# A change to a kernel

A Trainium2 kernel in raw Bass. Each change is traced through the code before it is run; then its result is given, and at the end why.

## The inputs

From the reference program:

~~~python
D_MODEL = 1024
BATCH = 1
SEQ = 1024
DEPTH = 1
CHUNK = 64
N_MEM = 256
EPS = 1e-6
GLA_HEADS = 4
GLA_DK = 64
GLA_DV = 128
GLA_WIDTH = GLA_HEADS * GLA_DV
GLA_KW = GLA_HEADS * GLA_DK
GATE_RANK = 16
GATE_TAU = 16.0
SG_WIDTH = D_MODEL - GLA_WIDTH
SG_GROUPS = 4
SG_GROUP_CH = SG_WIDTH // SG_GROUPS
SG_BLOCK = 128
X_HEADS = 4
X_HEAD_DIM = D_MODEL // X_HEADS
D_FF = -(-8 * D_MODEL // (3 * 256)) * 256
OFF_Q = 0
OFF_K = OFF_Q + GLA_KW
OFF_V = OFF_K + GLA_KW
OFF_G = OFF_V + GLA_WIDTH
OFF_A = OFF_G + GLA_WIDTH
OFF_U = OFF_A + GATE_RANK
OFF_SV = OFF_U + SG_WIDTH
D_IN = OFF_SV + SG_WIDTH
kernel_name = "hybrid_gla_gmlp_memxattn_sandwich"
_drawn_inputs = setup_inputs
def setup_inputs(seed: int = 0) -> dict:
    key = jax.random.key(seed)
    ks = jax.random.split(key, 24)
    L = DEPTH
    def w(k, shape, fan_in):
        return jax.random.normal(k, shape, jnp.float32) * (fan_in ** -0.5)
    def gain(k, shape):
        return 1.0 + 0.02 * jax.random.normal(k, shape, jnp.float32)
    def small(k, shape):
        return 0.02 * jax.random.normal(k, shape, jnp.float32)
    return {
        "x": jax.random.normal(ks[0], (BATCH, SEQ, D_MODEL), jnp.float32),
        "mem": jax.random.normal(ks[1], (BATCH, N_MEM, D_MODEL), jnp.float32),
        "norm_mix_pre": gain(ks[2], (L, D_MODEL)),
        "w_in": w(ks[3], (L, D_MODEL, D_IN), D_MODEL),
        "w_gate_up": w(ks[4], (L, GATE_RANK, GLA_KW), GATE_RANK),
        "b_gate": 0.5 + 0.1 * jax.random.normal(ks[5], (L, GLA_KW), jnp.float32),
        "gla_onorm": gain(ks[6], (L, GLA_WIDTH)),
        "sg_ln_g": gain(ks[7], (L, SG_WIDTH)),
        "sg_ln_b": small(ks[8], (L, SG_WIDTH)),
        "w_spatial": 0.5 * w(ks[9], (L, SG_GROUPS, SG_BLOCK, SG_BLOCK), SG_BLOCK),
        "b_spatial": gain(ks[10], (L, SG_GROUPS, SG_BLOCK)),
        "w_out": w(ks[11], (L, GLA_WIDTH + SG_WIDTH, D_MODEL), GLA_WIDTH + SG_WIDTH),
        "norm_mix_post": gain(ks[12], (L, D_MODEL)),
        "norm_x_pre": gain(ks[13], (L, D_MODEL)),
        "norm_mem": gain(ks[14], (L, D_MODEL)),
        "w_xq": w(ks[15], (L, D_MODEL, D_MODEL), D_MODEL),
        "w_xkv": w(ks[16], (L, D_MODEL, 2 * D_MODEL), D_MODEL),
        "w_xo": w(ks[17], (L, D_MODEL, D_MODEL), D_MODEL),
        "norm_x_post": gain(ks[18], (L, D_MODEL)),
        "norm_ffn_pre": gain(ks[19], (L, D_MODEL)),
        "w_ffn_gu": w(ks[20], (L, D_MODEL, 2 * D_FF), D_MODEL),
        "w_ffn_down": w(ks[21], (L, D_FF, D_MODEL), D_FF),
        "norm_ffn_post": gain(ks[22], (L, D_MODEL)),
    }
def setup_inputs(seed=0):
    import zlib
    import numpy as np
    out = dict(_drawn_inputs(seed))
    spreads = {}
    factors = {'gla_onorm': 5.458,
     'sg_ln_g': 8.0,
     'sg_ln_b': 8.0,
     'b_spatial': 5.197,
     'norm_mix_post': 3.613,
     'norm_x_pre': 4.205,
     'norm_mem': 2.992,
     'norm_x_post': 13.821,
     'norm_ffn_pre': 11.247,
     'norm_ffn_post': 22.961}
    for name, (base, spread) in spreads.items():
        noise = np.random.default_rng([zlib.crc32(name.encode()), seed]).standard_normal(out[name].shape)
        drawn = base * np.exp(spread * noise) if base else spread * noise
        out[name] = __import__('jax').numpy.asarray(drawn.astype(out[name].dtype))
    for name, factor in factors.items():
        out[name] = (out[name] * factor).astype(out[name].dtype)
    return out
~~~

## The kernel

This version passes the check below. Parts that the changes do not touch are left out, as marked.

~~~python
from contextlib import ExitStack
import concourse.bass as bass
from concourse import mybir
F32 = mybir.dt.float32
F32R = mybir.dt.float32r
ACT = mybir.ActivationFunctionType
ALU = mybir.AluOpType
AX = mybir.AxisListType
P = 128
EPS = 1e-6
CHUNK = 64
HEADS = 4
DK, DV = 64, 128
RANK = 16
GATE_TAU = 16.0
# ... lines 16 to 18 left out
def build(nc, x, x_t, mem, mem_t, w_in, w_a, w_gate_up, b_gate, sg_ln_g, sg_ln_b,
          w_spatial, w_out, norm_mix_post, w_xq, w_xkv,
          w_xo, norm_x_post, norm_ffn_pre, w_ffn_gu, w_ffn_down, norm_ffn_post, out):
    _, T, D = x.shape
    NM = mem.shape[1]
    KT, TT, MT = D // P, T // P, NM // P
    CW = 512
    GW = HEADS * DV
    KW = HEADS * DK
# ... lines 28 to 40 left out
    t_dram = [{name: nc.dram_tensor(f"block_{st}_{name}", [2, P, 2 * CW], F32, kind="Internal").ap()
# ... lines 42 to 86 left out
    STEPS = []
# ... lines 88 to 154 left out
        at = {("xq", 1): [("xq", 0, j) for j in (0, 2, 4, 6)],
              ("xv", 0): [("xq", 1, j) for j in (1, 2, 4, 5)]}.get((name, b))
# ... lines 157 to 186 left out
    with ctx:
        base = (nc.sbuf_base + 63) // 64 * 64
        K = 1024
        at = {}
# ... lines 191 to 197 left out
        def place(name, shape, dt, offset):
            return nc.alloc_sbuf_tensor_at(name, shape, dt, offset=offset)
        def little(name, shape, dt=F32):
            size = 4
            for s in shape[1:]:
                size *= s
            o = small[0]
            small[0] += (size + 31) // 32 * 32
            assert small[0] <= nc.sbuf_usable_end, small[0] - nc.sbuf_usable_end
            return place(name, shape, dt, o)
# ... lines 208 to 212 left out
        raw_act = place("raw_act", [P, KT, T], F32, at["act_hi"])
        memT_raw = place("memT_raw", [P, KT, NM], F32, at["act_hi"])
        xT_raw = place("xT_raw", [P, KT, T], F32, at["act_lo"])
# ... lines 216 to 220 left out
        wo_raw = place("wo_raw", [P, KT, CW], F32, at["w_lo"] + 16 * K)
        b_at = [(at["raw"], at["raw"] + 4 * K), (at["raw"] + 8 * K, at["gain"]),
                (at["w_lo"], at["w_lo"] + 4 * K), (at["w_lo"] + 8 * K, at["w_lo"] + 12 * K)]
# ... lines 224 to 226 left out
        s_at = {"s1": at["w_lo"] + 16 * K, "s2": at["w_hi"] + 16 * K, "s3": at["w_hi"]}
        s_hi = {n: place(n + "_hi", [P, 4, CW], F32R, o)[:, :, :] for n, o in s_at.items()}
        s_lo = {n: place(n + "_lo", [P, 4, CW], F32R, o + 8 * K)[:, :, :] for n, o in s_at.items()}
        s_raw = {n: place(n + "_raw", [P, 4, CW], F32, o + 8 * K)[:, :, :] for n, o in s_at.items()}
# ... lines 231 to 234 left out
        kv_lo = place("kv_lo", [P, 2 * KT, NM], F32R, at["resid"] + 16 * K)
        half = place("half", [P, TT, CW], F32, at["half"])
        memT_hi = place("memT_hi", [P, KT, NM], F32R, at["half"])
        memT_lo = place("memT_lo", [P, KT, NM], F32R, at["half"] + 8 * K)
# ... lines 239 to 245 stand in the diff
        stage = place("stage", [P, 3, CW], F32, at["gain"])
        stage_a = [place(f"stage_a{i}", [P, CW], F32, at["act_hi"] + (24 + 2 * i) * K) for i in range(3)]
        a_rows = place("a_rows", [P, 2, P], F32, at["spare"])
        stage_b = place("stage_b", [P, 3, CW], F32, at["half"] + 8 * K)
        wa_hi, wa_lo = (w[:, CNO[("qk", 0)] % 2, :, KW - RANK:KW] for w in (w_hi, w_lo))
        wsT = little("wsT", [P, HEADS, P])
        ident = little("ident", [P, P])
# ... lines 253 to 258 stand in the diff
        NVEC = sum(w for _, w in VECTORS)
        mem_first = place("mem_first", [P, NVEC + 4 * NM], F32, at["columns"])
        columns = mem_first[:, 0:NVEC]
        assert 4 * NVEC == at["act_hi"] - at["columns"]
# ... lines 263 to 270 left out
        mhalf = little("mhalf", [P, 4])
        ss = little("ss", [P, 2, 4])
        ssh = little("ssh", [P, TT])
        var = little("var", [P, 4])
        rstd = little("rstd", [P, 4, 4])
        mem_rstd, x_rstd, x_eps = little("mem_rstd", [P, MT]), little("x_rstd", [P, TT]), little("x_eps", [P, TT])
        bn = little("bn", [P, 6])
        mv = little("mv", [P, 2, 2])
        top = little("top", [P, 2, 2])
        den = little("den", [P, 2, 2])
        wraw = [[place("wraw0", [P, 2, CW], F32, at["raw"]), place("wraw1", [P, 2, CW], F32, at["raw"] + 4 * K)],
                [place("wraw2", [P, 2, CW], F32, at["resid"] + 16 * K), place("wraw3", [P, 2, CW], F32, at["tok"])]]
        gain_pre = place("gain_pre", [P, D], F32, at["raw"] + 8 * K)
        t2 = [place(f"t2_{i}", [P, CW], F32, at["gain"] + 2 * i * K) for i in range(2)]
# ... lines 285 to 340 left out
        ps = ctx.enter_context(nc.psum_tensor("ps", [P, 8, CW], F32))
# ... lines 342 to 355 left out
        def z_psum(t):
            return ps[:, (Z, O)[t % 2], 0:KW]
# ... lines 358 to 366 left out
        def sem(name):
            return ctx.enter_context(nc.semaphore(name))
        raw_landed = [sem(f"raw_landed{i}") for i in range(NRAW_DEEP)]
        gu_landed = [raw_landed[2 * i:2 * i + 2] for i in range(3)]
        small_landed, part_landed = sem("small_landed"), sem("part_landed")
# ... lines 372 to 375 left out
        consts = sem("consts")
# ... lines 377 to 381 left out
        ws_landed, ws_ready = sem("ws_landed"), sem("ws_ready")
        hi_split, lo_split = sem("hi_split"), sem("lo_split")
        squared, rstd_ready, xh_ready = sem("squared"), sem("rstd_ready"), sem("xh_ready")
        tr_done, tr_hi, tr_lo, tr_lower = sem("tr_done"), sem("tr_hi"), sem("tr_lo"), sem("tr_lower")
# ... lines 386 to 391 stand in the diff
        u_done, state_ready, o_done, gla_ready = (sem("u_done"), sem("state_ready"), sem("o_done"),
                                                  sem("gla_ready"))
        bn_ready, ln_ready, sg_done, mix_ready = sem("bn_ready"), sem("ln_ready"), sem("sg_done"), sem("mix_ready")
        b_landed, b_hi_done, b_lo_done = [sem(f"b_landed{i}") for i in range(4)], sem("b_hi_done"), sem("b_lo_done")
# ... lines 396 to 437 left out
        def bank(n, w=CW):
            return ps[:, n % MM_BANKS, 0:w]
# ... lines 440 to 498 left out
        def _(sp):
# ... lines 500 to 522 left out
            def block_in(q):
# ... lines 524 to 528 left out
                if name in ("p1", "p2", "p3"):
                    src = w_in[v + {"p1": 0, "p2": 2, "p3": 6}[name] + h]
                else:
                    t = {"p6": "t2", "p5": "t1", "p7": "t3", "p4": "t4"}[name]
                    sp.wait_ge(t_summed, 128 * st + {"t1": 48, "t2": 80, "t3": 96, "t4": 128}[t])
                    src = t_dram[st][t][h]
                sp.dma_start(b_raw[q % 4][:, :, :], src.rearrange("p (k n) -> p k n", k=2)).then_inc(b_landed[q % 4], 16)
# ... lines 536 to 674 left out
        def _(pool):
            own = [0]
            def link(ins):
                own[0] += 1
                ins.then_inc(pool_own, 1)
                pool.wait_ge(pool_own, own[0])
# ... lines 681 to 684 left out
            pool.memset(wg[:, :], 0.0).then_inc(pool_own, 1)
            own[0] = 5
            pool.wait_ge(pool_own, 5)
            pool.affine_select(out=ident[:, :], in_=ident[:, :], compare_op=ALU.not_equal, fill=1.0,
                               base=0, pattern=[[-1, P]], channel_multiplier=1).then_inc(consts, 1)
            link(pool.affine_select(out=later[:, :], in_=later[:, :], compare_op=ALU.is_gt, fill=0.0,
                                    base=0, pattern=[[-1, P]], channel_multiplier=1))
            pool.memset(later[CHUNK:P, 0:CHUNK], 0.0).then_inc(consts, 1)
            pool.memset(inchunk[0:CHUNK, 0:1], 1.0).then_inc(consts, 1)
            pool.memset(inchunk[CHUNK:P, 1:2], 1.0).then_inc(consts, 1)
            pool.wait_ge(consts, 4)
            def rstd_of(job):
# ... lines 697 to 701 left out
                else:
                    pool.wait_ge(squared, squares(job))
                    s = squares(job) - 1
                    if kind == "gla":
                        n = 4
                        link(pool.tensor_scalar(var[:, 0:4], ss[:, s % 2, 0:4], x_eps[:, t:t + 1], None, ALU.add))
                    else:
# ... lines 709 to 713 left out
                        link(pool.tensor_scalar(var[:, 0:1], ss[:, s % 2, 0:1], other, EPS,
# ... lines 715 to 719 left out
                elif kind == "x":
                    dst = x_rstd[:, t:t + 1]
                    link(pool.tensor_scalar(x_eps[:, t:t + 1], var[:, 0:1], EPS, None, ALU.mult))
# ... lines 723 to 725 left out
            def store(n):
# ... lines 727 to 729 left out
                    pool.wait_ge(free_act, free_count(SNO["xo", b, r], "act"))
                else:
                    pool.wait_ge(free_dve, free_count(SNO["xq", b, r], "dve"))
                pool.dma_start((o_dram if o else s_dram)[4 * b + r // 2][:, r % 2 * CW:(r % 2 + 1) * CW],
# ... lines 734 to 740 stand in the diff
                return ap.rearrange("j p n -> p j n")
            def block_sum(st, r):
                t, v = t_dram[st], (4, 12)[st]
                b11, b21, b12, b22 = (w_in[v + o:v + o + 2] for o in (0, 2, 4, 6))
                dst, src, add = (("t1", b11, False), ("t3", b22, False), ("t1", b12, True), ("t2", t["t1"], False),
# ... lines 746 to 748 left out
                if add:
                    pool.dma_start(rows(t[dst]), rows(src), accum_op=ALU.add).then_inc(t_summed, 16)
                else:
                    pool.dma_start(rows(t[dst]), rows(src)).then_inc(t_summed, 16)
            for n in range(len(STEPS)):
                if n == X_SUMMED:
                    for no in range(9):
# ... lines 756 to 762 stand in the diff
                for t in X_SQUARE.get(n, ()):
                    rstd_of(("x", t))
                if n in at_step:
                    store(at_step[n])
            pool.wait_ge(squared, squares(("x", 7)))
            pool.memset(state[:, 1, 1, :, :], 0.0).then_inc(consts, 1)
            pool.wait_ge(consts, 7)
# ... lines 770 to 777 left out
            pool.tensor_tensor(out=s_raw["s3"], in0=s_raw["s3"], in1=s_tmp["s3"],
                               op=ALU.subtract).then_inc(s3_made, 1)
# ... lines 780 to 794 left out
            for i in range(FT):
# ... lines 796 to 818 left out
                pool.tensor_tensor(out=s2b, in0=p5, in1=r11, op=ALU.subtract).then_inc(pool_sums, 1)
# ... lines 820 to 822 left out
                pool.tensor_tensor(out=s4b, in0=u2, in1=s2b, op=ALU.subtract).then_inc(pool_sums, 1)
# ... lines 824 to 833 left out
        def _(act):
            own = [0]
            def link(ins):
                own[0] += 1
                ins.then_inc(act_own, 1)
                act.wait_ge(act_own, own[0])
# ... lines 840 to 856 left out
            def in_square(g):
# ... lines 858 to 860 left out
                if kind == "mem" or t + 2 < TT:
                    u = t if kind == "mem" else t + 2
                    act.dma_start(tok[:, t % 2, :], xd[u]).then_inc(tok_landed[t % 2], 16)
            def tr_evac(g):
# ... lines 865 to 869 left out
                if g[0] == "xn3":
# ... lines 871 to 874 left out
                    if t < 4:
                        act.wait_ge(x_back[t], 32)
                        halves = ps[:, b0:b0 + 2, :].rearrange("p b (k n) -> p k b n", k=KT)
                        nc.scalar.activation(resid[:, t, :].rearrange("p (k b n) -> p k b n", k=KT, b=2), halves,
                                             ACT.Copy).then_inc(x_raw, 1)
                        nc.scalar.activation(act_hi[:, :, cols].rearrange("p k (b n) -> p k b n", b=2), halves,
                                             ACT.Copy).then_inc(tr_hi, 2)
                    else:
                        act.wait_ge(x_back[t], 32)
                        nc.scalar.activation(resid[:, t, 0:CW].rearrange("p (a n) -> p a n", a=4), both[:, 0:4, :],
                                             ACT.Copy).then_inc(tr_hi, 1)
# ... lines 886 to 888 left out
                        nc.scalar.activation(act_hi[:, 4:8, cols], both[:, 4:8, :], ACT.Copy).then_inc(tr_hi, 1)
                    return
                for b in range(2):
                    nc.scalar.activation(tr_target(g, b, True), tr_bank(g, b), ACT.Copy).then_inc(tr_hi, 1)
# ... lines 893 to 896 left out
            def gate(t):
                act.wait_ge(z_read, t + 1)
                zt = resid[:, t, 0:KW]
# ... lines 900 to 902 left out
            def evac(n):
                kind, b, t = STEPS[n]
                if kind in ("xk", "xv"):
                    act.wait_ge(mm_done, n + 1)
                    f = 4 * b + t + (KT if kind == "xv" else 0)
                    nc.scalar.activation(kv_hi[:, f, :], bank(n, NM), ACT.Copy).then_inc(kv_hi_done, 1)
                elif kind == "xo":
# ... lines 910 to 915 left out
                    nc.scalar.activation(stage_of(m), bank(n), ACT.Copy,
                                         scale=mem_rstd[:, t % MT:t % MT + 1]).then_inc(free_act, 1)
                elif kind == "k":
                    act.wait_ge(mm_done, n + 1)
                    if t == 0:
                        act.wait_ge(consts, 6)
# ... lines 922 to 929 stand in the diff
                        gate(t - 2)
                elif kind in ("vg", "su"):
                    block_evac(n, int(kind == "su"), BLOCKS[b], t)
                elif kind in ("wo", "o"):
                    act.wait_ge(mm_done, n + 1)
                    if b == 0:
                        act.wait_ge(xx_act, 24)
                        m = y_first(kind, t)
                        nc.scalar.activation(JUNK, bank(n), ACT.Square, scale=D ** -0.5,
                                             accum_out=ssh[:, t:t + 1]).then_inc(y_squared, 1)
                        act.wait_ge(y_squared, m)
                    else:
                        square((kind + "_y", t), [bank(n)])
                elif kind == "s":
                    act.wait_ge(top_ready, 8 * b + t + 1)
                    dst = half[:, t, :] if b == 0 else tok[:, t % 2, 0:CW]
                    if b == 1 and t >= 2:
                        act.wait_ge(tr_done, TRNO["probs", t - 2] + 1)
                    for h in range(2):
                        ins = nc.scalar.activation(dst[:, h * NM:(h + 1) * NM], bank(n)[:, h * NM:(h + 1) * NM],
                                                   ACT.Exp, bias=top[:, t % 2, h:h + 1], scale=XD ** -0.5,
# ... lines 951 to 955 left out
            def block_evac(n, st, name, i):
# ... lines 957 to 961 left out
                if name == "p1":
# ... lines 963 to 967 left out
                    nc.scalar.activation(half[:, i, :], ps[:, i, :], ACT.Copy, scale=lo).then_inc(xx_act, 1)
                    if st == 0 and i < 2:
                        gate(TT - 2 + i)
                elif name == "p6":
                    act.wait_ge(gla_ready if st else kdec_ready, i + 1)
                    nc.scalar.activation(resid[:, i, cs], ps[:, i, :], ACT.Copy, scale=lo).then_inc(xx_act, 1)
                elif name == "p5":
                    act.wait_ge(gla_ready if st else kdec_ready, 5 + i)
                    nc.scalar.activation(resid[:, 4 + i, cs], rolling(i), ACT.Copy, scale=up).then_inc(rl_act, 1)
                else:
                    if st:
                        act.wait_ge(u_done, 5 + i)
                    nc.scalar.activation(half[:, 4 + i, :], ps[:, i, :], ACT.Gelu_apprx_tanh if st else ACT.Copy,
                                         scale=up).then_inc(xx_act, 1)
            def block_finish(st, name, i):
# ... lines 983 to 991 left out
                elif name == "p7":
                    act.wait_ge(xx_dve, 4 * st + i + 1)
                    v = resid[:, 4 + i, cs]
                    nc.scalar.activation(v, v, ACT.Gelu_apprx_tanh if st else ACT.Silu, scale=-1.0).then_inc(
                        u_ready if st else g_ready, 1)
            def suffix(t):
                act.wait_ge(suf_done, t + 1)
                b = suf_psum(t)
                nc.scalar.activation(resid[:, t, KW:2 * KW], ps[:, b, 0:KW], ACT.Exp,
                                     scale=1.0 / GATE_TAU).then_inc(act_own, 1)
                nc.scalar.activation(decay[:, t, :], ps[:, b, KW:KW + 4], ACT.Exp,
                                     scale=1.0 / GATE_TAU).then_inc(suf_read, 1)
                own[0] += 1
            def readout(t):
# ... lines 1006 to 1010 left out
                nc.scalar.activation(resid[:, t, CW:D].rearrange("p (a b n) -> p b a n", a=2, b=2),
                                     ps[:, U:O + 1, 2 * P:2 * P + 2 * DV].rearrange("p b (a n) -> p b a n", a=2),
                                     ACT.Copy).then_inc(o_read, 1)
                act.wait_ge(o_read, t + 1)
                square(("gla", t), [o_row(t, h) for h in range(HEADS)], spare[:, :])
            def block_split(q):
# ... lines 1017 to 1023 left out
                nc.scalar.activation(b_hi[q % 4][:, :, :], b_raw[q % 4][:, :, :], ACT.Copy).then_inc(b_hi_done, 1)
            def s1_scale():
                act.wait_ge(xt_landed[0], 48)
                for k in range(4):
                    v = s_tmp["s1"][:, k, :]
                    nc.scalar.activation(v, v, ACT.Copy, scale=pre["mix"][:, 4 + k:5 + k]).then_inc(s1_scaled, 1)
            def s_split(name):
                if name == "s3":
                    act.wait_ge(s3_made, 1)
                    for k in range(4):
                        nc.scalar.activation(s_hi[name][:, k, :], s_raw[name][:, k, :], ACT.Copy,
                                             scale=pre["mix"][:, k:k + 1]).then_inc(s_hi_done, 1)
                    return
                act.wait_ge(s_made, 4 * S_NO[name] + 4)
                nc.scalar.activation(s_hi[name], s_raw[name], ACT.Copy).then_inc(s_hi_done, 1)
# ... lines 1039 to 1041 left out
            def ring_in(n):
# ... lines 1043 to 1051 left out
                nc.scalar.activation(w_hi[:, 1, n % RING, :], b_of(kind, i), ACT.Copy).then_inc(ring_hi, 1)
            def pair_in(n):
# ... lines 1054 to 1061 left out
                nc.scalar.activation(pair_at(m, True), pairs[n % 4], ACT.Copy).then_inc(ring_hi, 2)
            def sum1_in(t):
                act.wait_ge(s1_sum, t - 3)
                act.wait_ge(resid_ready, TT + (4 if t < 7 else 8))
                nc.scalar.activation(sums12_hi[:, t - 4, 0:4, :], resid[:, t, 0:CW].rearrange("p (a n) -> p a n", a=4),
                                     ACT.Copy).then_inc(s1_hi, 1)
            def sum2_in(t):
                act.wait_ge(s2_sum, t - 3)
                nc.scalar.activation(sums12_hi[:, t - 4, 4:8, :], resid[:, t, CW:D].rearrange("p (a n) -> p a n", a=4),
                                     ACT.Copy).then_inc(s2_hi, 1)
# ... lines 1072 to 1110 left out
            def xt_split(k):
# ... lines 1112 to 1119 left out
                nc.scalar.activation(act_hi[:, k, :], xT_raw[:, k, :], ACT.Copy,
                                     scale=pre["mix"][:, k:k + 1]).then_inc(xt_hi, 1)
            nc.scalar.preload_act_table_set("natural_log_exp_and_others")
            for h in range(2):
                act.wait_ge(mem_landed[h], 16)
                for k in ((0, 1), (4, 5, 6, 7))[h]:
                    nc.scalar.activation(memT_hi[:, k, :], mem_raw(k), ACT.Copy,
                                         scale=pre["mem"][:, k:k + 1]).then_inc(mem_hi, 1)
# ... lines 1128 to 1228 left out
        def _(dve):
            own = [0]
            def link(ins):
                own[0] += 1
                ins.then_inc(dve_own, 1)
                dve.wait_ge(dve_own, own[0])
            def xh(g):
# ... lines 1236 to 1239 left out
                src = resid[:, t, :]
# ... lines 1241 to 1244 left out
                if kind == "xn3":
                    dve.wait_ge(gains_landed, 80)
                    nc.vector.scalar_tensor_tensor(out=tok[:, t % 2, :], in0=src, scalar=r, in1=gain_pre[:, :],
                                                   op0=ALU.mult, op1=ALU.mult).then_inc(xh_ready, 1)
                    return
                nc.vector.tensor_scalar(tok[:, t % 2, :], src, r, None, ALU.mult).then_inc(xh_ready, 1)
            def tr_evac(g):
                n = TRNO[g]
                if g[0] == "xn3":
# ... lines 1254 to 1257 left out
                    if t < 4:
                        dve.wait_ge(tr_hi, 2 * n + 2)
                        hi, lo = (w[:, :, cols].rearrange("p k (b n) -> p k b n", b=2) for w in (act_hi, act_lo))
                        nc.vector.tensor_tensor(lo, ps[:, b0:b0 + 2, :].rearrange("p b (k n) -> p k b n", k=KT),
                                                hi.bitcast(F32), ALU.subtract).then_inc(tr_lo, 2)
# ... lines 1263 to 1270 left out
                    nc.vector.tensor_tensor(a[:, 0:4, :], a[:, 0:4, :], both[:, 0:4, :],
                                            ALU.subtract).then_inc(dve_own, 1)
# ... lines 1273 to 1278 left out
                    nc.vector.tensor_tensor(b[:, 4:8, :], both[:, 4:8, :], a[:, 0:4, :],
                                            ALU.subtract).then_inc(s2_sum, 1)
# ... lines 1281 to 1284 left out
                    nc.vector.tensor_tensor(act_lo[:, 4:8, cols], both[:, 4:8, :],
                                            act_hi[:, 4:8, cols].bitcast(F32), ALU.subtract).then_inc(tr_lo, 2)
                    dve.wait_ge(s2_sum, t - 3)
                    nc.vector.tensor_tensor(a[:, 4:8, :], a[:, 4:8, :], b[:, 4:8, :],
                                            ALU.subtract).then_inc(s4_sum, 1)
                    return
                for b in range(2):
                    dve.wait_ge(tr_hi, 2 * n + b + 1)
                    nc.vector.tensor_tensor(tr_target(g, b, False), tr_bank(g, b),
                                            tr_target(g, b, True).bitcast(F32), ALU.subtract).then_inc(tr_lo, 1)
# ... lines 1295 to 1312 left out
            def gate_rows(t):
# ... lines 1314 to 1316 left out
                nc.vector.tensor_copy(aT[:, t * P:(t + 1) * P], a_psum(t)).then_inc(a_ready, 1)
            def gate(t):
                dve.wait_ge(z_done, t + 1)
                zm, za = resid[:, t, KW:2 * KW], resid[:, t, 0:KW]
                link(nc.vector.tensor_scalar(zm, z_psum(t), 0.0, None, ALU.min))
                nc.vector.scalar_tensor_tensor(out=za, in0=zm, scalar=2.0, in1=z_psum(t),
                                               op0=ALU.mult, op1=ALU.subtract).then_inc(z_read, 1)
                dve.wait_ge(gate_l, t + 1)
                nc.vector.tensor_tensor(za, zm, za, ALU.subtract).then_inc(loga_ready, 1)
            def evac(n):
                kind, b, t = STEPS[n]
                if kind in ("xk", "xv"):
                    f = 4 * b + t + (KT if kind == "xv" else 0)
                    dve.wait_ge(kv_hi_done, f + 1)
                    nc.vector.tensor_tensor(kv_lo[:, f, :], bank(n, NM), kv_hi[:, f, :].bitcast(F32),
                                            ALU.subtract).then_inc(free_dve, 1)
                elif kind == "xq":
# ... lines 1334 to 1338 left out
                    nc.vector.tensor_tensor(stage_of(m), bank(n), mem_rows, ALU.mult).then_inc(free_dve, 1)
                elif kind == "q":
                    pair, hf = 1 - t // 2, t % 2
                    dve.wait_ge(mm_done, n + 1)
                    o = CW + KW + pair * P
                    nc.vector.tensor_scalar(resid[:, 4 * hf:4 * hf + 4, o:o + P],
# ... lines 1345 to 1350 stand in the diff
                        gate(t - 2)
                elif kind in ("vg", "su"):
                    block_add(n, int(kind == "su"), BLOCKS[b], t)
                    if kind == "vg" and b == 0 and t < 2:
# ... lines 1355 to 1357 left out
                elif kind in ("wo", "o"):
# ... lines 1359 to 1369 left out
                    if b == 0:
                        nc.vector.tensor_tensor(dst, bank(n), gain[:, 0:CW], ALU.mult).then_inc(free_dve, 1)
                    else:
                        nc.vector.tensor_tensor(spare[:, :], bank(n), gain[:, CW:D], ALU.mult).then_inc(free_dve, 1)
                        dve.wait_ge(free_dve, free_count(n, "dve"))
                        return lambda: residual(kind, t)
                elif kind == "s":
# ... lines 1377 to 1381 left out
                    nc.vector.tensor_scalar(top[:, t % 2, :], top[:, t % 2, :], -(XD ** -0.5), None,
                                            ALU.mult).then_inc(top_ready, 1)
# ... lines 1384 to 1397 left out
            def block_add(n, st, name, i):
# ... lines 1399 to 1403 left out
                if name == "p2":
                    dve.wait_ge(xx_act, 12 * st + i + 1)
                    v = half[:, i, :]
                    nc.vector.scalar_tensor_tensor(out=v, in0=rolling(i), scalar=lo, in1=v,
                                                   op0=ALU.mult, op1=ALU.add).then_inc(rl_dve, 1)
                    return
                if name == "p7":
                    dve.wait_ge(rl_act, 4 * st + i + 1)
                    v = resid[:, 4 + i, cs]
                    nc.vector.scalar_tensor_tensor(out=v, in0=ps[:, i, :], scalar=up, in1=v,
                                                   op0=ALU.mult, op1=ALU.subtract).then_inc(xx_dve, 1)
                    return
                v = resid[:, i, cs]
                if name == "p5":
                    dve.wait_ge(rl_act, 4 * st + i + 1)
                    dve.wait_ge(xx_act, 12 * st + 4 + i + 1)
                    nc.vector.scalar_tensor_tensor(out=v, in0=rolling(i), scalar=lo, in1=v,
                                                   op0=ALU.mult, op1=ALU.subtract).then_inc(rl_dve, 1)
                    return
                dve.wait_ge(rl_dve, 12 * st + 4 + i + 1)
                nc.vector.scalar_tensor_tensor(out=v, in0=rolling(i), scalar=lo, in1=v,
                                               op0=ALU.mult, op1=ALU.add).then_inc(rl_dve, 1)
            def decayed_keys(t):
# ... lines 1427 to 1429 left out
                nc.vector.tensor_tensor(kk, kk, resid[:, t, KW:2 * KW], ALU.mult).then_inc(kdec_ready, 1)
# ... lines 1431 to 1473 left out
            def block_split(q):
                dve.wait_ge(b_hi_done, q + 1)
                nc.vector.tensor_tensor(b_lo[q % 4][:, :, :], b_raw[q % 4][:, :, :], b_hi[q % 4][:, :, :].bitcast(F32),
                                        ALU.subtract).then_inc(b_lo_done, 1)
# ... lines 1478 to 1526 left out
            def ring_out(n):
                kind, i = SEQ[n]
                dve.wait_ge(ring_hi, n + 1)
                nc.vector.tensor_tensor(w_lo[:, 1, n % RING, :], b_of(kind, i),
                                        w_hi[:, 1, n % RING, :].bitcast(F32), ALU.subtract).then_inc(ring_lo, 1)
            def pair_out(n):
                m = ORDER[n]
                dve.wait_ge(ring_hi, NPROD + 2 * n + 2)
                nc.vector.tensor_tensor(pair_at(m, False), pairs[n % 4], pair_at(m, True).bitcast(F32),
                                        ALU.subtract).then_inc(ring_lo, 2)
            def sum1_out(t):
                up = slice(t * P, (t + 1) * P)
                dve.wait_ge(s1_hi, t - 3)
                nc.vector.tensor_tensor(act_hi[:, 0:4, up], resid[:, t, 0:CW].rearrange("p (a n) -> p a n", a=4),
                                        sums12_hi[:, t - 4, 0:4, :].bitcast(F32), ALU.subtract).then_inc(s1_ready, 1)
            def sum2_out(t):
                up = slice(t * P, (t + 1) * P)
                dve.wait_ge(s2_hi, t - 3)
                nc.vector.tensor_tensor(act_lo[:, 0:4, up], resid[:, t, CW:D].rearrange("p (a n) -> p a n", a=4),
                                        sums12_hi[:, t - 4, 4:8, :].bitcast(F32), ALU.subtract).then_inc(s2_ready, 1)
            def sum34_out(t):
# ... lines 1548 to 1550 left out
                nc.vector.tensor_tensor(sums34_lo[:, :, cols], resid[:, j, :].rearrange("p (a n) -> p a n", a=8),
                                        sums34_hi[:, :, cols].bitcast(F32), ALU.subtract).then_inc(s34_ready, 1)
            def gu_sum1(i):
                for h in range(2):
                    dve.wait_ge(gu_landed[gu_set(i)][h], gu_count(i, h))
                nc.vector.tensor_tensor(gate_up(i, 2), gate_up(i, 0), gate_up(i, 2),
                                        ALU.subtract).then_inc(t_done[i % 2], 1)
            def gu_sum3(i):
                nc.vector.tensor_tensor(gate_up(i, 0), gate_up(i, 1), gate_up(i, 0),
                                        ALU.subtract).then_inc(t_done[i % 2], 1)
            def gu_sum2(i):
                dve.wait_ge(t_done[i % 2], 4 * (i // 2) + 1)
                nc.vector.tensor_tensor(t2[i % 2][:, :], gate_up(i, 1), gate_up(i, 2), ALU.subtract).then_inc(t_done[i % 2], 1)
            def gu_sum4(i):
                dve.wait_ge(t_done[i % 2], 4 * (i // 2) + 3)
                nc.vector.tensor_tensor(gate_up(i, 3), gate_up(i, 3), t2[i % 2][:, :], ALU.subtract).then_inc(t_done[i % 2], 1)
            def gu_add(n):
# ... lines 1568 to 1572 left out
                elif kind == "p3":
# ... lines 1574 to 1579 left out
                    nc.vector.tensor_tensor(u, u, p1b[i % 2], ALU.mult).then_inc(h0_done, 1)
# ... lines 1581 to 1584 left out
                elif kind == "p4":
                    dve.wait_ge(up1_done, i + 1)
                    dve.wait_ge(silu1_done, i + 1)
                    nc.vector.tensor_tensor(p5b[i % 3], p5b[i % 3], g1b[i % 2], ALU.mult).then_inc(h1_done, 1)
            def wd_sum(k, s):
                if s == 0:
                    dve.wait_ge(wd_landed, 32 * (k + 1))
                    nc.vector.tensor_tensor(wd[0], wd[1], wd[0], ALU.subtract).then_inc(wd_summed, 1)
                    nc.vector.tensor_tensor(wd[1], wd[3], wd[1], ALU.subtract).then_inc(wd_summed, 1)
                    return
                dve.wait_ge(wd_summed, 4 * k + 2)
                nc.vector.tensor_tensor(wd[3], wd[3], wd[0], ALU.subtract).then_inc(wd_summed, 1)
                dve.wait_ge(wd_summed, 4 * k + 3)
                nc.vector.tensor_tensor(wd[2], wd[2], wd[3], ALU.subtract).then_inc(wd_summed, 1)
# ... lines 1599 to 1605 left out
            def xt_split(k):
                dve.wait_ge(xt_hi, XT_NO[k] + 1)
                nc.vector.scalar_tensor_tensor(out=act_lo[:, k, :], in0=xT_raw[:, k, :],
                                               scalar=pre["mix"][:, k:k + 1], in1=act_hi[:, k, :].bitcast(F32),
                                               op0=ALU.mult, op1=ALU.subtract).then_inc(xt_lo, 1)
            dve.wait_ge(mem_landed[0], 16)
            for k in (2, 3):
                nc.vector.tensor_scalar(memT_hi[:, k, :], mem_raw(k), pre["mem"][:, k:k + 1], None,
                                        ALU.mult).then_inc(mem_hi_dve, 1)
            for h in range(2):
                dve.wait_ge(mem_landed[h], 16)
                for k in range(4 * h, 4 * h + 4):
                    wait_mem_hi(dve, k)
                    nc.vector.scalar_tensor_tensor(out=memT_lo[:, k, :], in0=mem_raw(k),
                                                   scalar=pre["mem"][:, k:k + 1], in1=memT_hi[:, k, :].bitcast(F32),
                                                   op0=ALU.mult, op1=ALU.subtract).then_inc(mem_lo, 1)
# ... lines 1622 to 1624 left out
            for n in range(len(STEPS)):
# ... lines 1626 to 1664 left out
                if n == 5:
                    dve.wait_ge(consts, 1)
                    dve.wait_ge(rstd_ready, JNO["mem", 1] + 1)
                    for t in range(MT):
                        nc.vector.tensor_scalar(mem_cols[:, t, :], ident[:, :], 0.0, mem_rstd[:, t:t + 1],
                                                ALU.mult, ALU.add).then_inc(mem_cols_ready, 1)
# ... lines 1671 to 1673 left out
                        nc.vector.tensor_copy(mem_rows[:, h * NM:(h + 1) * NM],
                                              ps[:, TR, 0:NM]).then_inc(mem_rows_ready, 1)
                if STEPS[n] == ("xo", 1, 7):
                    dve.wait_ge(ws_landed, 16)
# ... lines 1678 to 1683 stand in the diff
                    link(nc.vector.tensor_copy(wa_hi, raw_a[:, :, :]))
                    nc.vector.tensor_tensor(wa_lo, raw_a[:, :, :], wa_hi.bitcast(F32),
                                            ALU.subtract).then_inc(wa_ready, 1)
                if then:
# ... lines 1688 to 1732 left out
            def final(t):
# ... lines 1734 to 1740 left out
                if h == 0:
                    nc.vector.tensor_tensor(two, two, gain_post[:, CW:D], ALU.mult).then_inc(scaled_done, 1)
                nc.vector.tensor_tensor(dst, one, gain_post[:, 0:CW], ALU.mult).then_inc(scaled_done, 1)
# ... lines 1744 to 1746 left out
                for part, src in ((1, two), (0, dst)) if h else ((0, dst), (1, two)):
                    dve.wait_ge(scaled_done, 2 * t + 2 if h == 0 else t + 9 - part)
                    cs = slice(part * CW, (part + 1) * CW)
                    nc.vector.scalar_tensor_tensor(out=resid[:, t, cs], in0=src, scalar=r, in1=resid[:, t, cs],
                                                   op0=ALU.mult, op1=ALU.add).then_inc(final_ready, 1)
# ... lines 1752 to 1761 left out
            for t in range(TT):
                if t == 4:
                    for u in range(4):
                        c = c22[u // 2][:, u % 2, :]
                        dve.wait_ge(c22_squared, u + 1)
                        nc.vector.tensor_tensor(c, c, gain_post[:, CW:D], ALU.mult).then_inc(scaled_done, 1)
                final(t)
        @block.tensor
        def _(pe):
# ... lines 1771 to 1775 left out
            def transposes(g):
# ... lines 1777 to 1793 left out
                for j, s in enumerate(tr_source(g)):
# ... lines 1795 to 1799 left out
                    for b in range(2):
                        rows = slice(b * CHUNK, (b + 1) * CHUNK)
                        ins = nc.tensor.transpose(ps[:, bank0 + b, j * CHUNK:(j + 1) * CHUNK], s[rows, :],
                                                  ident[rows, rows])
                ins.then_inc(tr_done, 1)
            def linear(n, t, w=CW, off=0):
                c = chunk_of(STEPS[n])
                s = c % 2
                for k in range(KT):
                    if n == FIRST[c] and k % 2 == 0:
                        pe.wait_ge(lo_split, splits(4 * c + k // 2))
                    ks = slice(t * P, (t + 1) * P)
                    ins = three(bank(n, w), (act_hi[:, k, ks], act_lo[:, k, ks]),
                                (w_hi[:, s, k, off:off + w], w_lo[:, s, k, off:off + w]), k == 0, k == KT - 1)
                    if n == len(STEPS) - 1 and k == 3:
# ... lines 1815 to 1830 stand in the diff
                nc.tensor.matmul(ps[:, O, 0:P], ident[:, :], ident[:, :], start=True, stop=True)
            def first_keys(n, t):
                fs = slice(t * P, (t + 1) * P)
                dst = bank(n, NM)
# ... lines 1835 to 1951 left out
            for n, (kind, b, t) in enumerate(STEPS):
# ... lines 1953 to 1987 left out
                elif kind == "xq":
# ... lines 1989 to 1993 left out
                    for h in range(2):
                        for f in range(2):
                            fo = 2 * h + f
                            ins = three(bank(n)[:, h * NM:(h + 1) * NM],
# ... lines 1998 to 2000 left out
                elif kind == "xo":
# ... lines 2002 to 2004 left out
                    for f in range(2):
# ... lines 2006 to 2008 left out
                        ins = three(bank(n), tuple(v[:, KT + k, m * P:(m + 1) * P] for v in (kv_hi, kv_lo)),
                                    (w_hi[:, s, k, :], w_lo[:, s, k, :]), f == 0, f == 1)
                    ins.then_inc(mm_done, 1)
                elif kind == "q":
# ... lines 2013 to 2015 left out
                    for k in range(KT):
                        if t == 0 and k % 2 == 0:
                            pe.wait_ge(lo_split, splits(4 * c + k // 2))
                        qs, ts = slice(pair * P, (pair + 1) * P), slice(hf * CW, (hf + 1) * CW)
                        ins = three(bank(n), (w_hi[:, s, k, qs], w_lo[:, s, k, qs]),
                                    (act_hi[:, k, ts], act_lo[:, k, ts]), k == 0, k == KT - 1)
# ... lines 2022 to 2028 stand in the diff
                    if t >= 2:
                        gate(t - 2)
                else:
# ... lines 2032 to 2157 left out
~~~

## The check

Each version is built for the chip and then run in the instruction-level simulator with its race detector on. The run must end, and the outputs must be finite and agree with the reference within bounds. A version can fail by a data race, a semaphore race, a deadlock, NaN or inf, wrong values, a read of memory that it has not written, or a refusal by the build. The simulator fills memory that was never written with NaN and refuses most reads of bytes that still belong to an earlier tile.

## Change 1, to the kernel above

~~~diff
--- before.py
+++ after.py
@@ -239,7 +239,7 @@
         raw_a = place("raw_a", [P, KT, RANK], F32, at["half"])
         tok = place("tok", [P, 2, D], F32, at["tok"])
         state = place("state", [P, 2, 2, 2, P], F32, at["tok"])
-        aT = place("aT", [P, T], F32, at["tok"] + 4 * K)
+        aT = place("aT", [P, T], F32R, at["tok"] + 4 * K)
         gain = place("gain", [P, D], F32, at["gain"])
         gain_ln = place("gain_ln", [P, D], F32, at["tok"] + 4 * K)
         spare = place("spare", [P, CW], F32, at["spare"])
@@ -253,6 +253,7 @@
         later = little("later", [P, P])
         inchunk = little("inchunk", [P, 2])
         wg = little("wg", [P, KW])
+        wg_parts = little("wg_parts", [P, KW], F32R)
         decay = little("decay", [P, TT, 4])
         mix_neg = little("mix_neg", [P, 4])
         VECTORS = [("mem", KT), ("mix", KT), ("x", KT), ("gla", HEADS), ("bsp", HEADS)]
@@ -386,6 +387,7 @@
         mm_done, free_act, free_dve = sem("mm_done"), sem("free_act"), sem("free_dve")
         kv_hi_done, wa_ready = sem("kv_hi_done"), sem("wa_ready")
         a_read, a_turned, a_ready = sem("a_read"), sem("a_turned"), sem("a_ready")
+        a_lo = sem("a_lo")
         z_done, z_read, gate_e, gate_l, loga_ready = (sem("z_done"), sem("z_read"), sem("gate_e"),
                                                       sem("gate_l"), sem("loga_ready"))
         suf_done, suf_read, kdec_ready = sem("suf_done"), sem("suf_read"), sem("kdec_ready")
@@ -734,7 +736,8 @@
                                stage_of(n)).then_inc(stored[stage_no(n)], 16)
             rstd_of(("mem", 0))
             rstd_of(("mem", 1))
-            for r, src in ((0, w_gate_up[0]), (CHUNK, b_gate[0:1, :])):
+            for r, src in ((0, w_gate_up[0]), (RANK, w_gate_up[0]), (2 * RANK, w_gate_up[0]),
+                           (2 * 32, b_gate[0:1, :]), (3 * 32, b_gate[0:1, :])):
                 pool.dma_start(wg[r:r + src.shape[0], :], src).then_inc(small_landed, 16)
             at_step = {SNO["xo" if n >= 16 else "xq", n % 16 // 8, n % 8]: n for n in range(32)}
             def rows(ap):
@@ -756,7 +759,8 @@
                         pool.wait_ge(stored[no], 16 * stage_uses(no, 32))
                     pool.memset(a_rows[:, :, :], 0.0).then_inc(consts, 1)
                     pool.wait_ge(consts, 5)
-                    pool.memset(a_rows[:, :, CHUNK:CHUNK + 1], 1.0).then_inc(consts, 1)
+                    pool.memset(a_rows[:, :, CHUNK:].rearrange("p g (j r) -> p g j r", j=2)[:, :, :, 0:1],
+                                1.0).then_inc(consts, 1)
                     pool.wait_ge(consts, 6)
                     block_sum(0, 0)
                     block_sum(0, 1)
@@ -922,8 +926,9 @@
                     act.wait_ge(rstd_ready, JNO["x", t] + 1)
                     if t >= 2:
                         act.wait_ge(a_turned, t - 1)
-                    nc.scalar.activation(a_rows[:, t % 2, 0:RANK], bank(n, RANK), ACT.Copy,
-                                         scale=x_rstd[:, t:t + 1]).then_inc(a_read, 1)
+                    for c in (0, 2 * RANK):
+                        nc.scalar.activation(a_rows[:, t % 2, c:c + RANK].bitcast(F32R), bank(n, RANK), ACT.Copy,
+                                             scale=x_rstd[:, t:t + 1]).then_inc(a_read, 1)
                     nc.scalar.activation(resid[:, t, CW:CW + KW], bank(n)[:, RANK:RANK + KW],
                                          ACT.Copy, scale=x_rstd[:, t:t + 1]).then_inc(free_act, 1)
                     if t >= 2:
@@ -1345,6 +1350,10 @@
                                             bank(n).rearrange("p (t n) -> p t n", t=4), DK ** -0.5, None,
                                             ALU.mult).then_inc(free_dve, 1)
                 elif kind == "k":
+                    dve.wait_ge(a_read, 2 * t + 1)
+                    nc.vector.scalar_tensor_tensor(out=a_rows[:, t % 2, RANK:2 * RANK].bitcast(F32R), in0=bank(n, RANK),
+                                                   scalar=x_rstd[:, t:t + 1], in1=a_rows[:, t % 2, 0:RANK],
+                                                   op0=ALU.mult, op1=ALU.subtract).then_inc(a_lo, 1)
                     if t:
                         gate_rows(t - 1)
                     if t >= 2:
@@ -1678,6 +1687,12 @@
                     nc.vector.memset(wsT[CHUNK:P, :, 0:CHUNK], 0.0).then_inc(ws_ready, 1)
                 if STEPS[n] == ("q", 0, 0):
                     link(nc.vector.tensor_scalar(mix_neg[:, :], pre["mix"][:, 0:4], -1.0, None, ALU.mult))
+                if STEPS[n] == ("q", 0, 1):
+                    dve.wait_ge(small_landed, 16 * 5)
+                    link(nc.vector.tensor_copy(wg_parts[:, :], wg[:, :]))
+                    for r in (slice(32, 64), slice(96, P)):
+                        nc.vector.tensor_tensor(wg_parts[r, :], wg[r, :], wg_parts[r, :].bitcast(F32),
+                                                ALU.subtract).then_inc(wa_ready, 1)
                 if STEPS[n] == ("q", 0, 2):
                     dve.wait_ge(part_landed, 16)
                     dve.wait_ge(mm_done, SNO["q", 0, 1] + 1)
@@ -1815,16 +1830,16 @@
                         transposes(("xn3", 6))
                 ins.then_inc(mm_done, 1)
             def turn_gate(t):
-                pe.wait_ge(a_read, t + 1)
+                pe.wait_ge(a_read, 2 * t + 2)
+                pe.wait_ge(a_lo, t + 1)
                 nc.tensor.transpose(a_psum(t), a_rows[:, t % 2, :], ident[:, :]).then_inc(a_turned, 1)
             def gate(t):
                 if t == 0:
-                    pe.wait_ge(small_landed, 16 * 2)
                     pe.wait_ge(consts, 7)
                 elif t >= 2:
                     pe.wait_ge(z_read, t - 1)
                 pe.wait_ge(a_ready, t + 1)
-                nc.tensor.matmul(z_psum(t), aT[:, t * P:(t + 1) * P], wg[:, :],
+                nc.tensor.matmul(z_psum(t), aT[:, t * P:(t + 1) * P], wg_parts[:, :],
                                  start=True, stop=True).then_inc(z_done, 1)
             pe.wait_ge(consts, 1)
             for _ in range(WARM):
@@ -2022,7 +2037,7 @@
                     ins.then_inc(mm_done, 1)
                 elif kind == "k":
                     if t == 0:
-                        pe.wait_ge(wa_ready, 1)
+                        pe.wait_ge(wa_ready, 3)
                     linear(n, t, RANK + KW, KW - RANK)
                     if t:
                         turn_gate(t - 1)
~~~

### Trace

1. The diff in order.
 - `aT` changes from F32 to F32R, at the same address.
 - `wg_parts` is a new [P, 256] F32R buffer of 1024 bytes per partition.
 - `a_lo` is a new semaphore.
 - `small_landed` gets five DMAs into `wg` at rows 0, 16, 32, 64 and 96.
 - The ones memset of `a_rows` covers two columns.
 - ACT writes the high part twice per step, at columns 0 and 32, so `a_read` rises by 2.
 - DVE writes the low part at columns 16:32 and increments `a_lo`.
 - DVE builds `wg_parts` at ("q",0,1), giving two `wa_ready` increments.
 - `turn_gate` waits `2 * t + 2` and `a_lo`.
 - `gate` drops its `small_landed` wait and multiplies by `wg_parts`.
 - The first "k" step waits `wa_ready` 3.

2. Do the contraction rows pair up? After the transpose, rows 0:16 hold a_hi, 16:32 a_lo, 32:48 a_hi, and 48:64 zero. `a_rows[:, :, CHUNK:]` is 64 columns split as j=2, r=32, and index 0 of each gives columns 64 and 96. In `wg`, rows 0:16, 16:32 and 32:48 hold w, while 64 and 96 hold b. `wg_parts` keeps the rounded value in 0:32 and 64:96, and the remainder in 32:64 and 96:128. The sum is a_hi·w_hi + a_lo·w_hi + a_hi·w_lo + b_hi + b_lo. Only a_lo·w_lo is missing, a product of two remainders. Values hold.

3. Is anything unwritten? `pool.memset(wg[:, :], 0.0)` covers the unnamed rows, and `a_rows` is cleared whole before the ones are set. `link(nc.vector.tensor_copy(wg_parts[:, :], wg[:, :]))` writes all 128 rows before the two subtractions. `gate_rows` writes `aT` under its F32R name. The three reads have their writers.

4. Are the `wg` accesses ordered? Pool waits `pool_own` 5 before it issues the DMAs, which follow the memset. Five sources give 5 × 16 = 80, and DVE waits `16 * 5`. This is the full total of the printed increments, so no partial count can pass. The DMA rows are disjoint. PE no longer reads `wg`, so its removed wait protects nothing, and the readiness of `wg_parts` passes through `wa_ready`.

5. `wa_ready`: DVE increments it twice at ("q",0,1) and once after `wa_lo` at ("q",0,2). The single printed wait is now 3, the total. The first "k" step comes before any `gate(t)`, so `wg_parts` is complete. The in-place subtractions read rounded rows written by the copy, and `link` waits for that copy. This matters, because the Trainium skill's Vector engine page warns that its drain does not make a same-engine read-after-write safe. The two subtractions touch different rows.

6. Are the operands legal? For r = 32:64 and 96:128, both SBUF inputs start in the same quadrant, so the different-quadrant hazard does not arise. The low-part instruction has `in0=bank(n, RANK)` as its only PSUM tensor, with `in1` and the scalar in SBUF at partition 0. The matmul has a K=128, M=128 stationary operand and 256 moving columns, both F32R, with 256 fp32 outputs in one bank. The values written as F32R survive an fp32 transpose, and the copy to `aT` rounds an already rounded value. The pool memset is a [P,2,2,1] pattern in SBUF. No rule is broken.

7. Counts of `a_read`: at t=0 ACT takes it to 1 and 2. DVE waits 1 and `turn_gate(0)` waits 2. At t=4 the values are 9 and 10 with waits 9 and 10, and at t=7 they are 15 and 16. The first high copy is complete when DVE subtracts it. `a_lo` reaches t+1, as PE waits.

8. Reuse of `a_rows`: at t=2 ACT waits `a_turned` 1 before writing slot 0. DVE writes columns 16:32 only after `a_read` 5, which comes after that wait, so the transpose of t=0 is finished. ACT's other columns, 32:48, are disjoint from DVE's read and write. ACT's waits for `consts` 6, `rstd_ready` and `mm_done` reach DVE through the same `a_read`. This closes.

9. DVE is now a second reader of `bank(n)` without a `free_dve` increment. Can PE overwrite it early? `turn_gate(t-1)` waits `a_lo` ≥ t and is issued in step t after its `linear`. Step t writes another bank if `MM_BANKS` is at least 2, and a later reuse of bank n sits behind that `turn_gate`. For t=7 the turn is issued in omitted lines. DVE's tail work falls in the first two "vg" steps, which suggests that it comes before the old bank returns, but the deciding line is left out.

10. Do ACT and DVE read the same bank together? Yes, they can. DVE is released by the first high copy at `2 * t + 1`, while ACT's copy to column 32 and its key copy still read `bank(n)`. These are read against read, so no data hazard exists. The PSUM page of the Trainium skill says that such reads do collide on the chip in one bank and quadrant. Whether the check's detector counts two reads is not stated. The printed passing code, in `xk`, makes DVE wait for ACT's only read, so it gives no example either way. This remains an open risk.

11. Is there a cycle? DVE at step t now needs ACT's first copy of step t. That needs `mm_done` of t and `a_turned` t-1, from `turn_gate(t-2)` in PE step t-1. That turn needs `a_lo` t-1, made in DVE step t-2. Before step t, PE's `gate(t-3)` needs `a_ready` t-2, made by `gate_rows(t-3)` in DVE step t-2. At t=7 these are `gate(4)` and `a_ready` 5, made in step 5. ACT's earlier `gate(t-3)` needs `z_read` t-2, from DVE step t-1. All edges point backward. The wait at ("q",0,1) needs only DMAs that Pool issues before its step loop.

12. Space: 1024 bytes are added to the little area, and the total cannot be formed from the printed lines. One more semaphore is added.

13. Weighing: values, counts, ordering and progress all close. The riskiest new access is DVE's read of `bank(n)`. Against overwriting, `pe.wait_ge(a_lo, t + 1)` closes it. Against ACT's simultaneous reads nothing orders it, and that would matter only if the detector treats two PSUM reads as a conflict. The forecast is a pass, with a data race as the main alternative.

Verdict before the run: it passes the check (chance of passing: 66 in 100).

### Result

The version failed with a data race.

~~~text
PsumBankConflict: PSUM bank conflict (core 0): DVE READ(ps) and the earlier Activation READ(ps) both use PSUM bank 1, partitions 0-31, and nothing orders them: the earlier instruction is Activation instruction #119 and engine DVE is only synchronized with Activation instructions through #117.
Prior Instruction I-2056 : ACT Activation out=[dt.float32@resid_81_set+512:[[8192, 128], [1, 256]]] in=[dt.float32@ps_set+528:[[4096, 128], [1, 256]], 0, dt.float32@x_rstd_115_set:[[8, 128], [1, 1]], 0] func=ActivationFunctionType.Copy  update:S[free_act]++1
Current Instruction I-4374 : DVE TensorScalarPtr wait:S[a_read]>=1 out=[dt.float32r@a_rows_98_set+16:[[256, 128], [1, 16]]] in=[dt.float32@ps_set+512:[[4096, 128], [1, 16]], dt.float32@x_rstd_115_set:[[8, 128], [1, 1]], dt.float32@a_rows_98_set:[[256, 128], [1, 16]]] op0=AluOpType.mult reverse0=False op1=AluOpType.subtract reverse1=False apply_transpose=False is_tensor_scalar_addr=False is_scalar_tensor_tensor=True is_tensor_tensor_scan=False negate_second_output=False  update:S[a_lo]++1
~~~

## Trying a fix

Step 10 found it: DVE's low-part read, released by `a_read` 1, meets ACT's key copy #119 in PSUM bank 1; `a_read` orders DVE only through #117. Both high copies must precede DVE's read, and the key copy must follow `a_lo`, so that `free_act` also covers DVE.

~~~diff
--- before.py
+++ after.py
@@ -930,4 +930,5 @@
                         nc.scalar.activation(a_rows[:, t % 2, c:c + RANK].bitcast(F32R), bank(n, RANK), ACT.Copy,
                                              scale=x_rstd[:, t:t + 1]).then_inc(a_read, 1)
+                    act.wait_ge(a_lo, t + 1)
                     nc.scalar.activation(resid[:, t, CW:CW + KW], bank(n)[:, RANK:RANK + KW],
                                          ACT.Copy, scale=x_rstd[:, t:t + 1]).then_inc(free_act, 1)
@@ -1351,5 +1352,5 @@
                                             ALU.mult).then_inc(free_dve, 1)
                 elif kind == "k":
-                    dve.wait_ge(a_read, 2 * t + 1)
+                    dve.wait_ge(a_read, 2 * t + 2)
                     nc.vector.scalar_tensor_tensor(out=a_rows[:, t % 2, RANK:2 * RANK].bitcast(F32R), in0=bank(n, RANK),
                                                    scalar=x_rstd[:, t:t + 1], in1=a_rows[:, t % 2, 0:RANK],
~~~

DVE's read now follows both high copies and precedes the key copy, whose `free_act` releases the bank. This also covers t=7. The new risk is a cycle, since ACT waits for DVE inside a step. From t=2 on, `gate(t - 2)` already makes ACT wait for `z_read` of the same DVE step; for t=0 and t=1 the order rests partly on left-out lines. A later fault may have been hidden, so some doubt remains. Chance of passing: 82 in 100.

The patched version passed the check.

The run confirms that the patched order passes, though not on a chip. It cures the fault: DVE now reads between ACT's high copies and its key copy. It gives up ACT and DVE reading together. The fault alone does not require "must follow `a_lo`": DVE could instead wait on `free_act` for all of ACT's reads. `free_act` would then not cover DVE's read, and the bank's reuse would rest on PE's wait for `a_lo`. That PE waits for `free_act` before it reuses a "k" bank, at t=7 as at every other t, rests on left-out PE lines. No run tested either hunk alone.

## Why change 1 failed

The deciding rule is on the Trainium skill's PSUM page and in the message: two engines may not access one bank and quadrant at once, reads against reads included. Before change 1, ACT was the only printed reader of a "k" step's `bank(n)`, so its own queue kept those reads apart.

A chip would be exposed: the page measured ScalarE-read with VectorE-read collisions raising `PSUM_COLLISION`, mostly with wrong data for the readers. This kernel was not run on a chip; a collision needs the reads to overlap in time.

The trace in hindsight. Step 10 conceded that nothing orders the pair, and then left the risk open because "Whether the check's detector counts two reads is not stated". The check fails a version by a data race, and the PSUM page includes reads against reads. `2 * t + 1` beside two `a_read` increments and a key copy that increments only `free_act` showed the gap on every t.

Step 10 was right that the passing code in "xk" does not show what the detector counts. It is still a pattern to follow: in "xk"/"xv" DVE waits `kv_hi_done` for ACT's only printed read of that bank, and change 1 departs from that order. Step 6 ended with "No rule is broken" after checking only operand forms. Step 13 said that ordering closes, although step 10 had found an unordered pair and step 9 had left the deciding line of the bank's reuse open, and it still forecast a pass.

To carry over. When a change lets a second engine read a PSUM bank, check that every access of the first engine to that bank, in the quadrants that the new read touches, is ordered before or after that read, not just the write of the data it needs: on trn2 two reads by different engines in one bank and quadrant collide when they happen at once.
